# A change to a kernel

A Trainium2 kernel in raw Bass for eight cores. Each change is traced through the code before it is run; then its result is given, and at the end why.

## The inputs

From the reference program:

~~~python
D_MODEL = 1024
BATCH = 16
SEQ = 2048
DEPTH = 1
NSA_HEADS = 8
NSA_KV_HEADS = 2
NSA_GROUP = NSA_HEADS // NSA_KV_HEADS
HEAD_DIM = 64
CMP_BLOCK = 32
CMP_STRIDE = 16
CMP_HIDDEN = 256
SEL_BLOCK = 64
SEL_TOPK = 8
WINDOW = 256
WIN_QBLOCK = 128
FORCE_SCORE = 1.0e4
RET_HEADS = 4
RET_QK_DIM = 64
RET_V_DIM = 128
RET_CHUNK = 128
D_FF = 4 * D_MODEL
ROPE_THETA = 10000.0
EPS = 1e-6
NEG_INF = -1.0e30
NSA_Q_DIM = NSA_HEADS * HEAD_DIM
NSA_KV_DIM = NSA_KV_HEADS * HEAD_DIM
NSA_GATE_DIM = 3 * NSA_HEADS
RET_QK_WIDTH = RET_HEADS * RET_QK_DIM
RET_V_WIDTH = RET_HEADS * RET_V_DIM
MIX_WIDTH = NSA_Q_DIM + RET_V_WIDTH
IN_SIZES = [NSA_Q_DIM, NSA_KV_DIM, NSA_KV_DIM, NSA_KV_DIM, NSA_KV_DIM, NSA_KV_DIM, NSA_KV_DIM,
            NSA_GATE_DIM, RET_QK_WIDTH, RET_QK_WIDTH, RET_V_WIDTH, RET_V_WIDTH]
IN_WIDTH = sum(IN_SIZES)
def setup_inputs(seed: int = 0) -> dict:
    key = jax.random.key(seed)
    ks = jax.random.split(key, 16)
    nrm = lambda k, shape, s: jax.random.normal(k, shape, jnp.float32) * s
    L = DEPTH
    return {
        "x": nrm(ks[0], (BATCH, SEQ, D_MODEL), 1.0),
        "ln1_w": 1.0 + nrm(ks[1], (L, D_MODEL), 0.02),
        "w_in": nrm(ks[2], (L, D_MODEL, IN_WIDTH), D_MODEL ** -0.5),
        "q_norm_w": 1.0 + nrm(ks[3], (L, HEAD_DIM), 0.02),
        "k_norm_w": 1.0 + nrm(ks[4], (L, 3, HEAD_DIM), 0.02),
        "cmp_pe_k": nrm(ks[5], (L, CMP_BLOCK, HEAD_DIM), 0.02),
        "cmp_pe_v": nrm(ks[6], (L, CMP_BLOCK, HEAD_DIM), 0.02),
        "cmp_wk1": nrm(ks[7], (L, CMP_BLOCK * HEAD_DIM, CMP_HIDDEN), (CMP_BLOCK * HEAD_DIM) ** -0.5),
        "cmp_wk2": nrm(ks[8], (L, CMP_HIDDEN, HEAD_DIM), CMP_HIDDEN ** -0.5),
        "cmp_wv1": nrm(ks[9], (L, CMP_BLOCK * HEAD_DIM, CMP_HIDDEN), (CMP_BLOCK * HEAD_DIM) ** -0.5),
        "cmp_wv2": nrm(ks[10], (L, CMP_HIDDEN, HEAD_DIM), CMP_HIDDEN ** -0.5),
        "ret_norm_w": 1.0 + nrm(ks[11], (L, RET_HEADS, RET_V_DIM), 0.02),
        "w_out": nrm(ks[12], (L, MIX_WIDTH, D_MODEL), MIX_WIDTH ** -0.5),
        "ln2_w": 1.0 + nrm(ks[13], (L, D_MODEL), 0.02),
        "w_up": nrm(ks[14], (L, D_MODEL, D_FF), D_MODEL ** -0.5),
        "w_down": nrm(ks[15], (L, D_FF, D_MODEL), D_FF ** -0.5),
    }
~~~

## The kernel

This version passes the check below. Parts that the changes do not touch are left out, as marked.

~~~python
from contextlib import ExitStack
import numpy as np
import concourse.bass as bass
import concourse.mybir as mybir
from concourse.bass_utils import run_bass_kernel_spmd
F32 = mybir.dt.float32
BF16 = mybir.dt.bfloat16
ALU = mybir.AluOpType
AF = mybir.ActivationFunctionType
NEG = -30000.0
S = 2048
D = 1024
CH = 512
# ... lines 14 to 30 left out
    half = 32
    inv = (10000.0 ** (-np.arange(half, dtype=np.float32) / half)).astype(np.float32)
    ang = np.arange(S, dtype=np.float32)[:, None] * inv[None, :]
    cos = np.cos(ang).astype(np.float32).T
    sin = np.sin(ang).astype(np.float32).T
# ... lines 36 to 48 left out
    cs = np.arange(127) * 16
# ... lines 50 to 77 left out
def build(NB=2, NCH=NCH_FULL, consts=None):
    nc = bass.Bass("TRN2", target_bir_lowering=False)
    gamma_c = consts["_gamma_c"]
    NT = NB * NCH
    def din(name, shape):
        return nc.dram_tensor(name, list(shape), F32, kind="ExternalInput").ap()
    x_d = din("x", [NB, S, D])
# ... lines 85 to 98 left out
    cd = {k: din(k, v.shape) for k, v in consts.items() if not k.startswith("_")}
    kept_d = nc.dram_tensor("kept", [26, 128, 4096], BF16, kind="Internal").ap()
    out_d = nc.dram_tensor("out", [NB, S, D], F32, kind="ExternalOutput").ap()
    pe, act, dve, pool, sp = nc.tensor, nc.scalar, nc.vector, nc.gpsimd, nc.sync
    with ExitStack() as es:
        def sb(name, shape, dt=F32):
            return es.enter_context(nc.sbuf_tensor("sb_" + name, list(shape), dt))[:]
# ... lines 106 to 113 stand in the diff
        ovl = sb("ovl", [128, 33], BF16)
        selbias = sb("selbias", [128, 16, 32], F32)
        dmatp = sb("dmatp", [128, 4, 128], F32)
# ... lines 117 to 140 left out
        xh = sb("xh", [128, 4, D], F32)
        tokb = sb("tokb", [128, 4, D], BF16)
        T8 = [sb(f"T8_{i}", [128, 8, CH], BF16) for i in range(2)]
        QT = sb("QT", [96, 8, CH], BF16)
        rqxT = sb("rqxT", [64, 4, CH], BF16)
        rkT = sb("rkT", [64, 4, CH], BF16)
        kz = sb("kz", [128, 4, 64], BF16)
        rv = sb("rv", [128, 4, 512], BF16)
# ... lines 149 to 151 left out
        ss = sb("ss", [128, 8 * NT], F32)
        rstd = sb("rstd", [128, 8 * NT], F32)
        sqb = [sb(f"sqb{i}", [128, CH], BF16) for i in range(2)]
# ... lines 155 to 162 stand in the diff
        HT = sb("HT", [128, 2, 64], BF16)
        score = sb("score", [128, 4, 32], F32)
# ... lines 165 to 167 left out
        mneg = sb("mneg", [128, 4, 96], BF16)
        rd = [sb(f"rd{i}", [128, 4], F32) for i in range(2)]
# ... lines 170 to 176 stand in the diff
        stv = sb("stv", [128, 4], F32)
        actT = [sb(f"actT{i}", [128, 4, CH], BF16) for i in range(2)]
        relu_t = sb("relu_t", [128, CH], F32)
# ... lines 180 to 186 stand in the diff
                 "ws_in0", "ws_in1", "ws_in2", "ws_in3", "kept_in0", "kept_in1", "kept_in2", "kept_in3",
                 "kept_out0", "kept_out1", "kept_out2", "kept_out3"]
        sems = {nm: es.enter_context(nc.semaphore(nm)) for nm in names}
        count = dict.fromkeys(names, 0)
        tok = {}
        def up(name, by=1):
            count[name] += by
# ... lines 194 to 215 stand in the diff
        WCOL = [0] * 4 + [1, 2, 3] + [None] * 4
        def rope_dst(n, i):
            t0 = (n % NCH) * CH
# ... lines 219 to 229 left out
        def attention_order(n):
            ci = n % NCH
            pieces = [("ret", n, s, p) for s in range(4) for p in range(9)][::-1]
            pend = []
            pushed = 0
            for g in range(2):
                for stage in ("c", "w", "s"):
                    kts = {"c": [0], "w": list(range(max(0, 4 * ci - 2), 4 * ci + 4)),
                           "s": list(range(4 * ci + 4))}[stage]
                    for r in range(4):
                        for kt in kts:
                            yield (stage + "_score", n, g, r, kt)
                            pend.append((stage, g, r, kt, kt == kts[0], kt == kts[-1]))
                            pushed += 1
                            final = stage == "s" and r == 3 and kt == kts[-1]
                            flush = final or (stage != "s" and r == 3 and kt == kts[-1])
                            while len(pend) > (0 if flush else 2):
                                stg, g_, r_, kt_, first, last = pend.pop(0)
                                yield (stg + "_pv", n, g_, r_, kt_, first, last)
                                if last:
                                    yield ("branch", n, g_, r_, stg)
                                    if pieces:
                                        yield pieces.pop()
                            if pushed % 3 == 0 and pieces:
                                yield pieces.pop()
                    if stage == "c":
                        yield ("topk", n, g)
                    if stage == "w":
                        yield ("maskT", n, g)
# ... lines 259 to 276 stand in the diff
                        yield ("vc", n)
# ... lines 278 to 283 stand in the diff
                            yield ("wfree", (n, "S2"))
                    if k >= 11:
                        yield ("rv", n, 2 * (k - 11))
                        yield ("rv", n, 2 * (k - 11) + 1)
# ... lines 288 to 293 stand in the diff
                for kv in range(2):
                    if n == 0:
                        yield ("bias", kv)
                    yield ("cmp1", n, kv)
# ... lines 298 to 304 stand in the diff
                    yield ("wout", n, t)
                    if t == 3:
# ... lines 307 to 335 stand in the diff
                kind = st[0]
                if kind == "init":
                    pe.wait_ge(*tok["ident"])
                    pe.wait_ge(*tok["init"])
                elif kind == "consts":
                    pe.wait_ge(*tok["const", 0])
# ... lines 342 to 347 stand in the diff
                        if what == "m":
                            pe.wait_ge(*tok["ret_out", n, t])
                        pe.wait_ge(*evac[b])
# ... lines 351 to 360 stand in the diff
                        b = k % 3
                        w = wslot((n, KEY[k]), "p (kc n) -> p kc n", kc=8)
                        if k in (0, 4, 5, 7):
                            pe.wait_ge(*tok["w", (n, KEY[k])])
                        if k == 0:
                            for t in range(4):
                                pe.wait_ge(*tok["feat", n, "x", t])
# ... lines 368 to 490 left out
                elif kind in ("c_score", "w_score", "s_score"):
# ... lines 492 to 506 left out
                    elif kind == "w_score":
# ... lines 508 to 516 left out
                        if qb == dg + 2:
                            mm = pe.matmul(bank[b][:, qb * 128:(qb + 1) * 128], ident, trigt, start=False, stop=True,
                                           skip_group_check=True)
                    else:
                        dg = kt - 4 * ci
# ... lines 522 to 526 left out
                        if dg >= 0:
                            mm = pe.matmul(bank[b][:, dg * 128:(dg + 1) * 128], ident, trile, start=False, stop=True,
                                           skip_group_check=True)
# ... lines 530 to 532 left out
                elif kind in ("c_pv", "w_pv", "s_pv"):
                    _, n, g, r, kt, first, last = st
# ... lines 535 to 541 stand in the diff
                    pe.wait_ge(*tok["exp", (n, g, r, kt), kind[0]])
# ... lines 543 to 569 left out
                elif kind == "ret":
                    _, n, s, p = st
                    ts_ = slice(s * 128, (s + 1) * 128)
                    if p == 0:
                        b = ring("A")
                        if s == 0:
                            pe.wait_ge(*tok["roped", n, 10])
                        pe.wait_ge(*evac[b])
                        for hr in range(4):
                            mm = pe.transpose(bankh[b][:, hr * 64:(hr + 1) * 64], rkT[:, hr, ts_], ident[0:64, 0:64])
# ... lines 580 to 591 stand in the diff
                        pe.wait_ge(*tok["state_bf", n, s])
                        pe.wait_ge(*tok["rv_rows", n, s])
# ... lines 594 to 600 stand in the diff
                        mm.then_inc(*up("pe_ret"))
                        tok["y", n, s] = b, at("pe_ret")
                    elif p == 4:
                        b = ring("A")
                        pe.wait_ge(*tok["kz", n, s])
                        pe.wait_ge(*evac[b])
                        for hr in range(4):
                            hs = slice(hr * 128, (hr + 1) * 128)
                            mm = pe.matmul(bank[b][0:64, hs], kz[:, hr, :], rv[:, s, hs], start=hr == 0, stop=hr == 3,
                                           skip_group_check=True)
                        mm.then_inc(*up("pe_ret"))
                        tok["kv_new", n, s] = b, at("pe_ret")
                elif kind == "wout":
# ... lines 614 to 627 stand in the diff
                        tok["wlast", (n, f"O{nh}")] = at("pe_wout")
                elif kind == "up":
                    _, n, fc, fs = st
                    w = wslot((n, "U", fc), "p (kc n) -> p kc n", kc=8)
                    b = ring("A")
                    if fs == 0:
                        pe.wait_ge(*tok["w", (n, "U", fc)])
                    if fc == 0 and fs == 0:
                        for t in range(4):
                            pe.wait_ge(*tok["feat", n, "h", t])
                    pe.wait_ge(*evac[b])
                    for kc in range(8):
                        mm = pe.matmul(bank[b], w[:, kc, fs * 128:(fs + 1) * 128], T8[1][:, kc, :],
                                       start=kc == 0, stop=kc == 7, skip_group_check=True)
                    mm.then_inc(*up("pe_up"))
                    tok["up", n, fc, fs] = b, at("pe_up")
                    tok["wlast", (n, "U", fc)] = at("pe_up")
# ... lines 645 to 651 stand in the diff
                    pe.wait_ge(*evac[b])
                    for fs in range(4):
                        mm = pe.matmul(bank[b], actT[fc % 2][:, fs, t * 128:(t + 1) * 128],
                                       w[:, fs, nh * 512:(nh + 1) * 512], start=fs == 0, stop=fs == 3,
                                       skip_group_check=True)
# ... lines 657 to 660 left out
        def act_program():
            slots = 0
            for st in order():
# ... lines 664 to 669 left out
                elif kind == "ln":
                    _, n, what, t = st
                    col = 8 * n + (4 if what == "h" else 0) + t
                    src = xs if what == "x" and n > 0 else xh[:, t, :]
                    if what == "h":
                        act.wait_ge(*tok["res", n, t])
                    elif n > 0:
# ... lines 677 to 685 stand in the diff
                                   scale=1.0 / D).then_inc(*up("act_ln"))
                    act.wait_ge(*at("act_ln"))
                    act.activation(rstd[:, col:col + 1], rstd[:, col:col + 1], AF.Exp,
                                   scale=-0.5).then_inc(*up("act_ln"))
                    tok["rs1", n, what, t] = at("act_ln")
                elif kind == "T" and st[2] == "m":
                    _, n, what, t = st
# ... lines 693 to 699 stand in the diff
                elif kind == "proj":
                    _, n, k = st
                    if k < NTASK and WCOL[k] is not None:
                        b, ready = tok["proj", n, k]
                        act.wait_ge(*ready)
                        act.activation(sqb[k % 2], bank[b], AF.Square).then_inc(*up("act_proj"))
# ... lines 706 to 832 left out
        def dve_program():
            chains = 0
            for st in order():
# ... lines 836 to 854 left out
                elif kind == "tail":
                    _, n = st
                    if n % NCH == 0:
# ... lines 858 to 860 left out
                        dve.memset(vcw, 0.0).then_inc(*up("dve_proj"))
                        tok["state_bf", n, 0] = at("dve_proj")
                    else:
# ... lines 864 to 868 left out
                        c.then_inc(*up("dve_proj"))
                    tok["tail", n] = at("dve_proj")
                elif kind == "ln":
                    _, n, what, t = st
# ... lines 873 to 879 stand in the diff
                    lnw, dst = (lnw1, T8[0]) if what == "x" else (lnw2, T8[1])
                    for half in range(2):
                        b, ready = tok["T", n, what, t, half]
                        dve.wait_ge(*ready)
                        dve.tensor_tensor(dst[:, half * 4:(half + 1) * 4, t * 128:(t + 1) * 128],
                                          bankh[b][:, 0:512].rearrange("p (j q) -> p j q", j=4),
                                          lnw[:, half * 4:(half + 1) * 4].unsqueeze(2).broadcast_to([128, 4, 128]),
                                          ALU.mult).then_inc(*up("dve_ln"))
                        evac[b] = tok["feat", n, what, t] = at("dve_ln")
                elif kind == "rope_norm":
                    _, n, j = st
                    if 0 <= j < NTASK and WCOL[j] is not None:
                        b, _ready = tok["proj", n, j]
                        dve.wait_ge(*tok["rs", n, j])
                        dve.scalar_tensor_tensor(qnb[j % 3], bank[b], qkw[:, WCOL[j]:WCOL[j] + 1], rstd_t[j % 2],
                                                 ALU.mult, ALU.mult).then_inc(*up("dve_proj"))
                        evac[b] = tok["qn", n, j] = at("dve_proj")
# ... lines 897 to 911 stand in the diff
                            dve.tensor_tensor(u, u, v, ALU.add).then_inc(*up("dve_proj"))
                            dve.wait_ge(*at("dve_proj"))
                            for dst, r0 in rope_dst(n, i):
# ... lines 915 to 921 left out
                        a.then_inc(*up("dve_proj"))
# ... lines 923 to 987 left out
                elif kind == "topk":
# ... lines 989 to 999 left out
                    dve.tensor_scalar(mneg[:, :, 64:96], sctmp, -NEG, NEG, ALU.mult, ALU.add).then_inc(*up("dve_topk"))
                    tok["mneg", n, g] = at("dve_topk")
                elif kind == "ret":
                    _, n, s, p = st
                    y = ysb[s % 2]
                    if p == 0:
                        b, ready = tok["kzT", n, s]
                        dve.wait_ge(*ready)
                        dve.tensor_tensor(kz, bankh[b][:, 0:256].rearrange("p (h d) -> p h d", h=4),
# ... lines 1009 to 1020 stand in the diff
                        dve.wait_ge(*at("dve_ret"))
                        dve.tensor_tensor(stv, stm, stm, ALU.mult).then_inc(*up("dve_ret"))
                        dve.wait_ge(*at("dve_ret"))
                        dve.scalar_tensor_tensor(stv, st1[:, n, s, 4:8], 1.0 / 128, stv, ALU.mult,
                                                 ALU.subtract).then_inc(*up("dve_ret"))
                        tok["var", n, s] = at("dve_ret")
                    elif p == 4:
                        b, ready = tok["kv_new", n, s]
                        dve.wait_ge(*ready)
# ... lines 1030 to 1033 left out
                        a.then_inc(*up("dve_ret"))
# ... lines 1035 to 1037 left out
                        dve.scalar_tensor_tensor(st2, stm, -1.0, stv, ALU.mult, ALU.mult).then_inc(*up("dve_ret"))
                        tok["yscale", n, s] = at("dve_ret")
                    elif p == 8:
# ... lines 1041 to 1045 left out
                        dve.tensor_tensor(tokb[:, s, 512:1024].rearrange("p (h v) -> p h v", h=4), y,
                                          rgs[:, s, :].rearrange("p (h v) -> p h v", h=4),
                                          ALU.mult).then_inc(*up("dve_ret"))
                        tok["ret_out", n, s] = tok["ysb_read", s % 2] = at("dve_ret")
                elif kind == "wout":
                    _, n, t = st
                    dve.wait_ge(*tok["x", n, t])
                    for nh in range(2):
                        b, ready = tok["wout", n, t, nh]
                        dst = xh[:, t, nh * 512:(nh + 1) * 512]
                        dve.wait_ge(*ready)
                        dve.tensor_tensor(dst, dst, bank[b], ALU.add).then_inc(*up("dve_res"))
                        evac[b] = tok["res", n, t] = tok["added", t, nh] = at("dve_res")
                elif kind == "down":
                    _, n, fc, t, nh = st
                    b, ready = tok["down", n, fc, t, nh]
                    dst = xh[:, t, nh * 512:(nh + 1) * 512]
# ... lines 1063 to 1069 stand in the diff
        def pool_program():
            def load(i):
                key = keys[i]
                slot = WS[i % 4]
# ... lines 1074 to 1076 left out
                if kind == "S1":
                    pool.dma_start(wslot(key, "p (kc n) -> p kc n", kc=8), cols(w_in_d, 512, 768)).then_inc(*up(name, 16))
# ... lines 1079 to 1097 left out
            for st in order():
                kind = st[0]
                if kind == "load":
                    pool.dma_start(ident, cd["c_ident"]).then_inc(*up("ident_in", 16))
                    tok["ident"] = at("ident_in")
                    load(0)
                    for dst, key in ((rt, "c_rt"), (onesb, "c_ones"), (cmpmask, "c_cmpmask"),
                                     (trile, "c_trile"), (trigt, "c_trigt"), (ovl, "c_ovl")):
                        pool.dma_start(dst, cd[key]).then_inc(*up("const_sw", 16))
                    for g in range(2):
                        pool.dma_start(ksT[64:96, g, :], cd["c_E"]).then_inc(*up("const_sw", 16))
                    pool.dma_start(pek, pek_d).then_inc(*up("const_sw", 16))
                    pool.dma_start(pev, pev_d).then_inc(*up("const_sw", 16))
                    pool.dma_start(wg, cols(w_in_d, 1280, 1304)).then_inc(*up("const_sw", 16))
                    pool.dma_start(wk2, wk2_d.rearrange("(mh p) d -> p mh d", p=128)).then_inc(*up("const_sw", 16))
                    pool.dma_start(wv2, wv2_d.rearrange("(mh p) d -> p mh d", p=128)).then_inc(*up("const_sw", 16))
                    tok["const", 0] = at("const_sw")
                    for i in range(1, 4):
# ... lines 1116 to 1143 stand in the diff
                        sp.dma_start(dst, src).then_inc(*up("const_in", 16))
                    tok["const", 1] = at("const_in")
# ... lines 1146 to 1184 stand in the diff
            for program in programs:
                next(program)
# ... lines 1187 to 1214 left out
    for ci in range(cores):
# ... lines 1216 to 1219 left out
def kernel(**inputs):
# ... lines 1221 to 1224 left out
    NB = 2
# ... lines 1226 to 1230 left out
~~~

## The check

Each version is built for the chip and then run in the instruction-level simulator with its race detector on. The run must end, and the outputs must be finite and agree with the reference within bounds. A version can fail by a data race, a semaphore race, a deadlock, NaN or inf, wrong values, a read of memory that it has not written, or a refusal by the build. The simulator fills memory that was never written with NaN and refuses most reads of bytes that still belong to an earlier tile. The race detector takes semaphore waits and drains, with what follows from them, as order. Queue order serves between TensorE's matmuls and transposes, except in the row-tile case below; on another engine it does not order a compute instruction's write after an earlier compute instruction's read, whatever the distance. It also counts as data races, when nothing orders them, two engines on one PSUM bank and 32-partition quadrant, reads included; two matmuls from different row tiles of one tiling mode into one bank and quadrant; and two Pool instructions in which different Q7 cores both read or both write the same 16 partitions, the cores being counted from each operand's start partition. A wait on an engine's compute instruction covers its earlier compute instructions. Most reads of SBUF or PSUM bytes last written under another tensor's name are refused, padding included.

## Change 1, to the kernel above

~~~diff
--- before.py
+++ after.py
@@ -106,8 +106,7 @@
         ident = sb("ident", [128, 128], BF16)
         rt = sb("rt", [128, 128], BF16)
         onesb = sb("onesb", [128, 128], BF16)
-        cos = sb("cos", [128, S], F32)
-        sin = sb("sin", [128, S], F32)
+        cs = sb("cs", [128, 2, CH], F32)
         cmpmask = sb("cmpmask", [128, S], BF16)
         trile = sb("trile", [128, 128], BF16)
         trigt = sb("trigt", [128, 128], BF16)
@@ -155,8 +154,10 @@
         rstd_t = [sb(f"rstd_t{i}", [128, CH], F32) for i in range(2)]
         qnb = [sb(f"qnb{i}", [128, CH], BF16) for i in range(3)]
         xs = sb("xs", [128, D], F32)
-        t1 = [xs[:, i * CH:(i + 1) * CH] for i in range(2)]
-        ysb = [xs[:, i * 512:(i + 1) * 512].rearrange("p (h v) -> p h v", h=4) for i in range(2)]
+        tokx = sb("tokx", [128, 2, D], BF16)
+        t1y = sb("t1y", [128, 2 * CH], F32)
+        t1 = [t1y[:, i * CH:(i + 1) * CH] for i in range(2)]
+        ysb = [t1y[:, i * 512:(i + 1) * 512].rearrange("p (h v) -> p h v", h=4) for i in range(2)]
         t2 = [sb(f"t2_{i}", [128, CH], F32) for i in range(2)]
         ysq = sb("ysq", [128, 4, 128], BF16)
         PT = [sb(f"PT{i}", [128, CH], BF16) for i in range(4)]
@@ -170,7 +171,7 @@
         rdi = [sb(f"rdi{i}", [128, 4], F32) for i in range(2)]
         ff = [sb(f"ff{i}", [128, 4], F32) for i in range(2)]
         otmp = sb("otmp", [128, 4, 64], F32)
-        innb = [sb(f"innb{i}", [128, 128], BF16) for i in range(4)]
+        innb = sb("innb", [128, 4, 128], BF16)
         st1 = sb("st1", [128, NT, 4, 8], F32)
         st2 = sb("st2", [128, 4], F32)
         stm = sb("stm", [128, 4], F32)
@@ -180,7 +181,7 @@
         WS = [sb(f"WS{i}", [128, 4096], BF16) for i in range(4)]
         bank = [es.enter_context(nc.psum_tensor(f"pb{i}", [128, 512], F32))[:] for i in range(8)]
         bankh = [b.bitcast(BF16) for b in bank]
-        names = ["const_in", "const_sw", "dve_init", "ident_in", "lnw1_in", "x_in0", "x_in1", "x_in2", "x_in3", "xs_in", "x_out",
+        names = ["const_in", "const_sw", "dve_init", "ident_in", "lnw1_in", "x_in0", "x_in1", "x_in2", "x_in3", "xs_in", "x_out0", "x_out1", "x_out2", "x_out3", "cs_in",
                  "pe_ln", "pe_proj", "pe_cmp", "pe_score", "pe_pv", "pe_ret", "pe_wout", "pe_up", "pe_down",
                  "act_ln", "act_proj", "act_cmp", "act_exp", "act_mask", "act_ret", "act_mix", "act_up",
                  "dve_ln", "dve_proj", "dve_cmp", "dve_branch", "dve_topk", "dve_ret", "dve_res",
@@ -194,22 +195,29 @@
             return sems[name], by
         def at(name):
             return sems[name], count[name]
+        def ffn_keys(n):
+            return [(n, "U", 0)] + [k for fc in range(8) for k in ([(n, "U", fc + 1)] if fc < 7 else []) + [(n, "D", fc)]]
         keys = []
         for n in range(NT):
-            keys += [(n, k) for k in ("S0", "S1", "S2", "S3", "S4", "S5", "CK", "CV", "O0", "O1")]
-            for fc in range(8):
-                keys += [(n, "U", fc), (n, "D", fc)]
+            keys += [(n, k) for k in ("S0", "S1", "S2", "S3", "S4", "S5", "CK", "CV")]
+            keys += ffn_keys(n - 1) if n > 0 else []
+            keys += [(n, "O0"), (n, "O1")]
+        keys += ffn_keys(NT - 1)
         item = {k: i for i, k in enumerate(keys)}
-        PER = 26
+        place = {}
+        for k in keys:
+            place.setdefault(k[1:], len(place))
+        fresh = [keys.index((0,) + k[1:]) == i for i, k in enumerate(keys)]
         def width(i):
             return 2048 if keys[i][1] == "S1" else 4096
         def wslot(key, pattern, **kw):
             return WS[item[key] % 4][:, 0:width(item[key])].rearrange(pattern, **kw)
         evac = [None] * 8
-        turn = {"A": 0, "B": 0}
+        BANKS = {"A": (0, 1, 2, 3), "acc": (4, 5), "down": (6, 7), "wout": (4, 5, 6, 7)}
+        turn = dict.fromkeys(BANKS, 0)
         def ring(which):
             turn[which] += 1
-            return (turn[which] - 1) % 5 if which == "A" else 5 + (turn[which] - 1) % 3
+            return BANKS[which][(turn[which] - 1) % len(BANKS[which])]
         NTASK = 11
         KEY = ["S0"] * 4 + ["S1"] + ["S2"] * 2 + ["S3"] * 4
         COL = [0, 128, 256, 384, 0, 0, 256, 0, 128, 256, 384]
@@ -259,18 +267,65 @@
             yield ("mix", n)
             while pieces:
                 yield pieces.pop()
+        def dense_order(n):
+            for fc in range(8):
+                if n > 0:
+                    if fc == 0:
+                        for fs in range(4):
+                            yield ("up", n - 1, 0, fs), 2
+                        yield ("wfree", (n - 1, "U", 0)), 0
+                    if fc < 7:
+                        for fs in range(4):
+                            yield ("up", n - 1, fc + 1, fs), 2
+                        yield ("wfree", (n - 1, "U", fc + 1)), 0
+                if n + 1 < NT:
+                    if 2 <= fc <= 5:
+                        yield ("T", n + 1, "x", fc - 2), 1
+                    if 1 <= fc <= 4:
+                        yield ("ln", n + 1, "x", fc - 1), 1
+                    if fc <= 3:
+                        yield ("xs", n + 1, fc), 0
+                if n > 0:
+                    for t in range(4):
+                        for nh in range(2):
+                            yield ("down", n - 1, fc, t, nh), 1
+                        if fc == 7:
+                            yield ("store", n - 1, t), 0
+                    yield ("wfree", (n - 1, "D", fc)), 0
+        def weight(st, ci):
+            if st[0] in ("c_score", "s_score"):
+                return 4.5 - (max(0, st[4] - 4 * ci) if st[0] == "s_score" else 0)
+            if st[0] == "w_score":
+                dg = st[4] - 4 * ci
+                return min(3, dg + 2) - max(0, dg) + 1.5
+            return {"ret": 2, "topk": 8, "maskT": 6}.get(st[0], 0)
+        def merged(n):
+            attention = list(attention_order(n))
+            dense = list(dense_order(n))
+            all_a = sum(weight(st, n % NCH) for st in attention)
+            all_d = sum(w for _, w in dense)
+            done_a = done_d = 0
+            at_ = 0
+            for st in attention:
+                yield st
+                done_a += weight(st, n % NCH)
+                while at_ < len(dense) and done_d * all_a * 0.95 <= done_a * all_d:
+                    yield dense[at_][0]
+                    done_d += dense[at_][1]
+                    at_ += 1
+            for st, _ in dense[at_:]:
+                yield st
         def order():
             yield ("load",)
             yield ("init",)
+            for t in range(5):
+                if t > 0:
+                    yield ("T", 0, "x", t - 1)
+                if t < 4:
+                    yield ("ln", 0, "x", t)
+            yield ("consts",)
             for n in range(NT):
-                yield ("xload", n)
                 yield ("tail", n)
-                if n == 0:
-                    for t in range(4):
-                        yield ("ln", 0, "x", t)
-                    for t in range(4):
-                        yield ("T", 0, "x", t)
-                    yield ("consts",)
                 for k in range(NTASK + 2):
                     yield ("proj", n, k)
                     if k == 4:
@@ -278,6 +333,8 @@
                     if k in (3, 4, 10):
                         yield ("wfree", (n, KEY[k]))
                     yield ("rope_norm", n, k - 1)
+                    if n > 0 and 3 <= k < 7:
+                        yield ("T", n - 1, "h", k - 3)
                     if 7 <= k < 11:
                         yield ("kvg", n, k - 7)
                         if k == 10:
@@ -288,6 +345,7 @@
                         if k == 12:
                             yield ("wfree", (n, "S4"))
                     yield ("rope", n, k - 2)
+                yield ("cosload", n + 1)
                 for t in range(4):
                     yield ("rg", n, t)
                 yield ("wfree", (n, "S5"))
@@ -298,7 +356,7 @@
                     yield ("wfree", (n, "CK" if kv == 0 else "CV"))
                     yield ("cmp2", n, kv)
                 yield ("cmp3", n)
-                yield from attention_order(n)
+                yield from merged(n)
                 for t in range(4):
                     yield ("T", n, "m", t)
                 for t in range(4):
@@ -307,29 +365,10 @@
                         yield ("wfree", (n, "O0"))
                         yield ("wfree", (n, "O1"))
                     yield ("ln", n, "h", t)
-                    if t >= 1:
-                        yield ("T", n, "h", t - 1)
-                yield ("T", n, "h", 3)
-                for fs in range(4):
-                    yield ("up", n, 0, fs)
-                yield ("wfree", (n, "U", 0))
-                for fc in range(8):
-                    if fc < 7:
-                        for fs in range(4):
-                            yield ("up", n, fc + 1, fs)
-                        yield ("wfree", (n, "U", fc + 1))
-                    if n + 1 < NT:
-                        if 2 <= fc <= 5:
-                            yield ("T", n + 1, "x", fc - 2)
-                        if 1 <= fc <= 4:
-                            yield ("ln", n + 1, "x", fc - 1)
-                        if fc <= 3:
-                            yield ("xs", n + 1, fc)
-                    for t in range(4):
-                        for nh in range(2):
-                            yield ("down", n, fc, t, nh)
-                    yield ("wfree", (n, "D", fc))
-                yield ("store", n)
+            for t in range(4):
+                yield ("T", NT - 1, "h", t)
+            for st, _ in dense_order(NT):
+                yield st
             yield ("end",)
         def pe_program():
             for st in order():
@@ -342,6 +381,7 @@
                     pe.wait_ge(*tok["const", 1])
                 elif kind == "T":
                     _, n, what, t = st
+                    rows = tokx[:, t % 2, :] if what == "x" else tokb[:, t, :]
                     for half in range(2):
                         b = ring("A")
                         pe.wait_ge(*tok["rows", n, what, t])
@@ -351,10 +391,10 @@
                         for j in range(4):
                             kc = half * 4 + j
                             mm = pe.transpose(bankh[b][:, j * 128:(j + 1) * 128],
-                                              tokb[:, t, kc * 128:(kc + 1) * 128], ident)
+                                              rows[:, kc * 128:(kc + 1) * 128], ident)
                         mm.then_inc(*up("pe_ln"))
                         tok["T", n, what, t, half] = b, at("pe_ln")
-                        tok["rows_read", t] = at("pe_ln")
+                        tok["rows_read", t % 2 if what == "x" else 2 + t] = at("pe_ln")
                 elif kind == "proj":
                     _, n, k = st
                     if k < NTASK:
@@ -535,7 +575,7 @@
                     slot, lo, hi = tok["PT", (n, g, r, kt), kind[0]]
                     pt = PT[slot]
                     if first:
-                        tok["acc", n, g, r] = ring("B")
+                        tok["acc", n, g, r] = ring("acc")
                     b = tok["acc", n, g, r]
                     o3 = bank[b][:, 0:260].rearrange("p (q e) -> p q e", q=4)
                     v = {"c_pv": vcmp_aug[:, g, 0:65], "w_pv": vw_aug[:, kt, g, 0:65], "s_pv": vs_aug[:, kt, g, 0:65]}
@@ -580,12 +620,13 @@
                         mm.then_inc(*up("pe_ret"))
                         tok["kzT", n, s] = b, at("pe_ret")
                     elif p == 1:
+                        b = ring("A")
+                        pe.wait_ge(*evac[b])
                         for hr in range(4):
-                            b = ring("A")
-                            pe.wait_ge(*evac[b])
-                            pe.matmul(bank[b][:, 0:128], rkT[:, hr, ts_], rqxT[:, hr, ts_], start=True, stop=True,
-                                      skip_group_check=True).then_inc(*up("pe_ret"))
-                            tok["inner", n, s, hr] = b, at("pe_ret")
+                            mm = pe.matmul(bank[b][:, hr * 128:(hr + 1) * 128], rkT[:, hr, ts_], rqxT[:, hr, ts_],
+                                           start=hr == 0, stop=hr == 3, skip_group_check=True)
+                        mm.then_inc(*up("pe_ret"))
+                        tok["inner", n, s] = b, at("pe_ret")
                     elif p == 2:
                         b = ring("A")
                         pe.wait_ge(*tok["innb", n, s])
@@ -594,7 +635,7 @@
                         pe.wait_ge(*evac[b])
                         for hr in range(4):
                             hs = slice(hr * 128, (hr + 1) * 128)
-                            pe.matmul(bank[b][:, hs], innb[hr], rv[:, s, hs], start=hr == 0, stop=False,
+                            pe.matmul(bank[b][:, hs], innb[:, hr, :], rv[:, s, hs], start=hr == 0, stop=False,
                                       skip_group_check=True)
                             mm = pe.matmul(bank[b][:, hs], rqxT[:, hr, ts_], state_bf[:, hr, :], start=False,
                                            stop=hr == 3, skip_group_check=True)
@@ -614,14 +655,14 @@
                     _, n, t = st
                     for nh in range(2):
                         w = wslot((n, f"O{nh}"), "p (kc n) -> p kc n", kc=8)
-                        b = ring("B")
+                        b = ring("wout")
                         if t == 0:
                             pe.wait_ge(*tok["w", (n, f"O{nh}")])
                         if nh == 0:
                             pe.wait_ge(*tok["feat", n, "m", t])
                         pe.wait_ge(*evac[b])
                         for kc in range(8):
-                            mm = pe.matmul(bank[b], T8[0][:, kc, t * 128:(t + 1) * 128], w[:, kc, :],
+                            mm = pe.matmul(bank[b], T8[1][:, kc, t * 128:(t + 1) * 128], w[:, kc, :],
                                            start=kc == 0, stop=kc == 7, skip_group_check=True)
                         mm.then_inc(*up("pe_wout"))
                         tok["wout", n, t, nh] = b, at("pe_wout")
@@ -645,7 +686,7 @@
                 elif kind == "down":
                     _, n, fc, t, nh = st
                     w = wslot((n, "D", fc), "p (fs n) -> p fs n", fs=4)
-                    b = ring("B")
+                    b = ring("down")
                     if t == 0 and nh == 0:
                         pe.wait_ge(*tok["w", (n, "D", fc)])
                         pe.wait_ge(*tok["actT", n, fc])
@@ -677,9 +718,10 @@
                         act.wait_ge(*tok["xs", n, t])
                     else:
                         act.wait_ge(*tok["x", n, t])
-                    if ("rows_read", t) in tok:
-                        act.wait_ge(*tok["rows_read", t])
-                    act.activation(tokb[:, t, :], src, AF.Square,
+                    slot = t % 2 if what == "x" else 2 + t
+                    if ("rows_read", slot) in tok:
+                        act.wait_ge(*tok["rows_read", slot])
+                    act.activation(tokx[:, t % 2, :] if what == "x" else tokb[:, t, :], src, AF.Square,
                                    accum_out=ss[:, col:col + 1]).then_inc(*up("act_ln"))
                     act.wait_ge(*at("act_ln"))
                     act.activation(rstd[:, col:col + 1], ss[:, col:col + 1], AF.Ln, bias=epsb,
@@ -693,7 +735,7 @@
                     for half in range(2):
                         b, ready = tok["T", n, what, t, half]
                         act.wait_ge(*ready)
-                        act.activation(T8[0][:, half * 4:(half + 1) * 4, t * 128:(t + 1) * 128],
+                        act.activation(T8[1][:, half * 4:(half + 1) * 4, t * 128:(t + 1) * 128],
                                        bankh[b][:, 0:512].rearrange("p (j q) -> p j q", j=4),
                                        AF.Copy).then_inc(*up("act_mix"))
                         evac[b] = tok["feat", n, what, t] = at("act_mix")
@@ -873,7 +915,7 @@
                     col = 8 * n + (4 if what == "h" else 0) + t
                     src = xs if what == "x" and n > 0 else xh[:, t, :]
                     dve.wait_ge(*tok["rs1", n, what, t])
-                    dve.tensor_scalar(tokb[:, t, :], src, rstd[:, col:col + 1], None, ALU.mult).then_inc(*up("dve_ln"))
+                    dve.tensor_scalar(tokx[:, t % 2, :] if what == "x" else tokb[:, t, :], src, rstd[:, col:col + 1], None, ALU.mult).then_inc(*up("dve_ln"))
                     tok["rows", n, what, t] = at("dve_ln")
                 elif kind == "T" and st[2] != "m":
                     _, n, what, t = st
@@ -897,15 +939,16 @@
                 elif kind == "rope":
                     _, n, i = st
                     if 0 <= i < NTASK:
-                        t0 = (n % NCH) * CH
                         b, ready = tok["rot", n, i]
                         u, v = t1[i % 2], t2[i % 2]
                         if i >= 2:
                             dve.wait_ge(*tok["roped", n, i - 2])
                         dve.wait_ge(*tok["qn", n, i])
-                        dve.tensor_tensor(u, qnb[i % 3], cos[:, t0:t0 + CH], ALU.mult)
+                        if i == 0:
+                            dve.wait_ge(*tok["cs", n])
+                        dve.tensor_tensor(u, qnb[i % 3], cs[:, 0, :], ALU.mult)
                         dve.wait_ge(*ready)
-                        dve.tensor_tensor(v, bank[b], sin[:, t0:t0 + CH], ALU.mult).then_inc(*up("dve_proj"))
+                        dve.tensor_tensor(v, bank[b], cs[:, 1, :], ALU.mult).then_inc(*up("dve_proj"))
                         evac[b] = at("dve_proj")
                         dve.wait_ge(*at("dve_proj"))
                         if i in (7, 8):
@@ -1009,12 +1052,11 @@
                                           zeta8.unsqueeze(2).broadcast_to([128, 4, 64]), ALU.mult).then_inc(*up("dve_ret"))
                         evac[b] = tok["kz", n, s] = at("dve_ret")
                     elif p == 1:
-                        for hr in range(4):
-                            b, ready = tok["inner", n, s, hr]
-                            dve.wait_ge(*ready)
-                            dve.tensor_tensor(innb[hr], bank[b][:, 0:128], dmatp[:, hr, :],
-                                              ALU.mult).then_inc(*up("dve_ret"))
-                            evac[b] = tok["innb", n, s] = at("dve_ret")
+                        b, ready = tok["inner", n, s]
+                        dve.wait_ge(*ready)
+                        dve.tensor_tensor(innb, bank[b].rearrange("p (h q) -> p h q", h=4), dmatp,
+                                          ALU.mult).then_inc(*up("dve_ret"))
+                        evac[b] = tok["innb", n, s] = at("dve_ret")
                     elif p == 3:
                         dve.wait_ge(*tok["stats", n, s])
                         dve.tensor_scalar(stm, st1[:, n, s, 0:4], 1.0 / 128, None, ALU.mult).then_inc(*up("dve_ret"))
@@ -1063,7 +1105,7 @@
                     dve.wait_ge(*ready)
                     dve.wait_ge(*tok["added", t, nh])
                     dve.tensor_tensor(dst, dst, bank[b], ALU.add).then_inc(*up("dve_res"))
-                    evac[b] = tok["added", t, nh] = tok["done", n] = at("dve_res")
+                    evac[b] = tok["added", t, nh] = tok["done", n, t] = at("dve_res")
                 yield
         def cols(w, a, b):
             return w[:, a:b].rearrange("(kc p) n -> p kc n", p=128)
@@ -1116,28 +1158,36 @@
                         load(i)
                 elif kind == "wfree":
                     i = item[st[1]] + 4
-                    if i < PER:
+                    if i < len(keys) and fresh[i]:
                         pool.wait_ge(*tok["wlast", st[1]])
-                        pool.wait_ge(*tok["kept", i - 4])
+                        if fresh[i - 4]:
+                            pool.wait_ge(*tok["kept", i - 4])
                         load(i)
                 yield
         def sp_program():
-            def xload(n):
-                for t in range(4):
-                    r0 = (n % NCH) * CH + t * 128
-                    sp.dma_start(xh[:, t, :], x_d[n // NCH, r0:r0 + 128, :]).then_inc(*up(f"x_in{t}", 16))
-                    tok["x", n, t] = at(f"x_in{t}")
-            def keep(j):
-                sp.wait_ge(*tok["w", keys[j]])
-                sp.dma_start(kept_d[j, :, 0:width(j)], WS[j % 4][:, 0:width(j)]).then_inc(*up(f"kept_out{j % 4}", 16))
-                tok["kept", j] = at(f"kept_out{j % 4}")
+            def xload(n, t):
+                r0 = (n % NCH) * CH + t * 128
+                sp.dma_start(xh[:, t, :], x_d[n // NCH, r0:r0 + 128, :]).then_inc(*up(f"x_in{t}", 16))
+                tok["x", n, t] = at(f"x_in{t}")
+            def cosload(n):
+                t0 = (n % NCH) * CH
+                sp.dma_start(cs[:, 0, :], cd["c_cos"][:, t0:t0 + CH]).then_inc(*up("cs_in", 16))
+                sp.dma_start(cs[:, 1, :], cd["c_sin"][:, t0:t0 + CH]).then_inc(*up("cs_in", 16))
+                tok["cs", n] = at("cs_in")
+            def keep(i):
+                sp.wait_ge(*tok["w", keys[i]])
+                sp.dma_start(kept_d[place[keys[i][1:]], :, 0:width(i)],
+                             WS[i % 4][:, 0:width(i)]).then_inc(*up(f"kept_out{i % 4}", 16))
+                tok["kept", i] = at(f"kept_out{i % 4}")
             for st in order():
                 kind = st[0]
                 if kind == "load":
                     sp.dma_start(lnw1, lnw1_d).then_inc(*up("lnw1_in", 16))
                     tok["lnw1"] = at("lnw1_in")
-                    xload(0)
-                    for dst, src in ((cos, cd["c_cos"]), (sin, cd["c_sin"]), (selbias, cd["c_selbias"]),
+                    for t in range(4):
+                        xload(0, t)
+                    cosload(0)
+                    for dst, src in ((selbias, cd["c_selbias"]),
                                      (dmatp, cd["c_dmatp"]), (zeta8, cd["c_zeta8"]), (xit, cd["c_xi"]),
                                      (lnw2, lnw2_d), (qkw, qkw_d),
                                      (retw, retw_d.broadcast_to([128, 512]))):
@@ -1146,39 +1196,46 @@
                 elif kind == "consts":
                     for j in range(2):
                         keep(j)
-                elif kind == "xload":
+                elif kind == "cosload":
                     _, n = st
-                    if n > 0:
-                        sp.wait_ge(*tok["stored", n - 1])
-                        xload(n)
+                    if n < NT:
+                        sp.wait_ge(*tok["roped", n - 1, NTASK - 1])
+                        cosload(n)
                 elif kind == "xs":
                     _, n, t = st
                     r0 = (n % NCH) * CH + t * 128
-                    sp.wait_ge(*(tok["rows", n, "x", t - 1] if t else tok["ret_out", n - 1, 3]))
+                    if t > 0:
+                        sp.wait_ge(*tok["rows", n, "x", t - 1])
+                    elif n > 1:
+                        sp.wait_ge(*tok["rows", n - 1, "x", 3])
                     sp.dma_start(xs, x_d[n // NCH, r0:r0 + 128, :]).then_inc(*up("xs_in", 16))
                     tok["xs", n, t] = at("xs_in")
                 elif kind == "wfree":
-                    j = item[st[1]] + 2
-                    if j < PER:
-                        keep(j)
-                    i = item[st[1]] + 4
-                    j = i % PER
-                    if PER <= i < len(keys):
+                    i = item[st[1]] + 2
+                    if i < len(keys) and fresh[i]:
+                        keep(i)
+                    i += 2
+                    if i < len(keys) and not fresh[i]:
                         sp.wait_ge(*tok["wlast", st[1]])
-                        sp.wait_ge(*tok["kept", j])
-                        if i - 4 < PER:
+                        sp.wait_ge(*tok["kept", keys.index((0,) + keys[i][1:])])
+                        if fresh[i - 4]:
                             sp.wait_ge(*tok["kept", i - 4])
-                        sp.dma_start(WS[i % 4][:, 0:width(i)], kept_d[j, :, 0:width(i)]).then_inc(*up(f"kept_in{i % 4}", 16))
+                        sp.dma_start(WS[i % 4][:, 0:width(i)], kept_d[place[keys[i][1:]], :, 0:width(i)]
+                                     ).then_inc(*up(f"kept_in{i % 4}", 16))
                         tok["w", keys[i]] = at(f"kept_in{i % 4}")
                 elif kind == "store":
-                    _, n = st
-                    t0 = (n % NCH) * CH
-                    sp.wait_ge(*tok["done", n])
-                    sp.dma_start(out_d[n // NCH, t0:t0 + CH, :].rearrange("(t p) d -> p t d", p=128), xh
-                                 ).then_inc(*up("x_out", 16))
-                    tok["stored", n] = at("x_out")
+                    _, n, t = st
+                    r0 = (n % NCH) * CH + t * 128
+                    sp.wait_ge(*tok["done", n, t])
+                    sp.dma_start(out_d[n // NCH, r0:r0 + 128, :], xh[:, t, :]).then_inc(*up(f"x_out{t}", 16))
+                    tok["stored", n, t] = at(f"x_out{t}")
+                    if n + 1 < NT:
+                        for q in ([t - 1] if t > 0 else []) + ([3] if t == 3 else []):
+                            sp.wait_ge(*tok["stored", n, q])
+                            xload(n + 1, q)
                 elif kind == "end":
-                    sp.wait_ge(*at("x_out"))
+                    for t in range(4):
+                        sp.wait_ge(*at(f"x_out{t}"))
                 yield
         programs = [pe_program(), act_program(), dve_program(), pool_program(), sp_program()]
         for _ in order():
~~~

### Trace

1. Hunks in order.
   - `cos`/`sin` become `cs` [128,2,512].
   - New `tokx` and `t1y`; `t1`/`ysb` move off `xs`; `innb` becomes one tensor.
   - Semaphores `x_out0..3` and `cs_in`.
   - `keys`, `place` and `fresh` are rebuilt. Ring A goes from banks 0-4 to 0-3; acc is 4,5; down 6,7; wout 4-7.
   - `dense_order`/`merged` put tile n-1's FFN and the x norm of n+1 into the attention of tile n. `("T", n - 1, "h", k - 3)` goes into the proj loop at k=3..6.
   - `cosload` is added. T, ln and wout use `tokx` or `T8[1]`. `ret` p 1 uses one bank.
   - Store and xload go row tile by row tile; the weight reload follows `fresh`/`place`.

2. Space. Per partition, 16 KiB of cos/sin leave; `cs` 4, `tokx` 4 and `t1y` 4 KiB arrive, and `innb` stays at 1 KiB. The total falls.

3. `cs`. Could the next tile's load overwrite it too soon? `cosload(n)` follows `sp.wait_ge(*tok["roped", n - 1, NTASK - 1])`, a DVE instruction after all 11 ropes' reads. `cs_in` rises by 32 per tile, and DVE waits for the full count at i=0, so both halves have landed. The next pair is issued only after roped 10, so no two tiles' loads share the count. This closes.

4. `t1y`. Rope i=0 of tile n+1 overwrites `ysb` of tile n. DVE first does `dve.wait_ge(*tok["qn", n, i])`, its own later instruction, which covers the p 8 reads of `y`. The writers of `ysb` are in lines left out; PE's p 0 waits `roped n,10` before any y exists.

5. `tokx`. Startup runs ln0, T0, ln1, T1, ln2. ln2 reuses slot 0 and waits `rows_read` 0, set by T0. In dense order fc=2 yields T0 then ln1, and fc=3 yields T1 then ln2, so the slot has been read there too. `tokb` uses keys 2+t, set by T m before ln h. Distinct keys, no stale slot.

6. `xs`. For t>0 SP waits `rows n,x,t-1`, which follows the ACT Square through `rs1`. At t=0 of n=1 nothing has used `xs`; at n=2 it waits `rows 1,x,3`. Ordered.

7. `T8`. T x of n+1 writes `T8[0]` through DVE after a PE transpose issued behind every proj and rg read of tile n, so DVE's wait on `tok["T"...]` covers those reads. T m's ACT write to `T8[1]` likewise waits a transpose behind all `up` matmuls. `up` waits the four `feat h`, and wout waits `feat m`.

8. `xh`. `store(n-1,t)` waits `done n-1,t`, last set by down fc=7, nh=1. At t=1 SP waits stored 0 and loads x of tile n into row tile 0; at t=3 it loads 2 and 3. All four `x` tokens exist before `wout n`, which waits them. Each `x_out{t}` has one store in flight. Closed by `stored`.

9. Weights. For n=0 the keys are S0..CV, O0, O1 at 0-9; tile 1's S0 is 10, not fresh, reloaded at wfree of item 6 after `kept 0`. FFN keys go U0, U1, D0, U2, D1, and dense order frees them in that order. `place` has 10+16=26 entries, the size of `kept`. A fresh load waits `wlast`, and `kept` where the old occupant was fresh. This closes.

10. `innb`. Four 128-column groups share one bank: hr=0 starts it, and the others have `start=False` on cleared bits in disjoint columns. As the Trainium skill's PSUM page states, such a matmul overwrites where the bit is clear. One DVE read of 512 columns evacuates the bank. Legal.

11. Rings acc, down and wout. down's evac is set in the same order item, and acc's branch comes just after the last pv. wout reuses 4-7 behind `evac[b]`. Nothing open is seen in these.

12. T h inside proj. proj takes `b = k % 3`, a fixed bank, not the ring. The bank is read by ACT, `act.activation(sqb[k % 2], bank[b], AF.Square)`, and by DVE in `rope_norm` j=k. `evac[b]` is set only there, in iteration k+1. In iteration k the order is `proj k`, `rope_norm k-1`, then T h, which takes `ring("A")` twice from banks 0-3. Can T take the bank that proj k has just filled?

13. Live banks are proj 3: 0; proj 4: 1; proj 5: 2; proj 6: 0. The printed loop shows no ring call between the four Ts (the PE bodies of `rope_norm`, `rope` and the gate are left out), so from start s the pairs are s,s+1; s+2,s+3; and again.
    - s=0: k=3 takes 0,1, hitting bank 0.
    - s=1: k=3 takes 1,2; k=4 takes 3,0, where proj 3 is already evacuated; k=5 takes 1,2, hitting bank 2.
    - s=2: k=3 takes 2,3; k=4 takes 0,1, hitting bank 1.
    - s=3: k=3 takes 3,0, hitting bank 0.

    Every start collides.

14. Does `pe.wait_ge(*evac[b])` close it? At that moment `evac[b]` holds the token of an earlier tenant, already evacuated before proj k wrote the bank, so the wait passes. T's other wait, `rows n-1,h,t`, belongs to the previous tile's ln. `rope_norm k-1` on PE can concern only the Square of k-1. No printed wait makes the transpose follow the Square of k.

15. Consequence. At n=1 PE writes transposes into a bank that ACT is reading or still has to read, with nothing between them. Per the Trainium skill's PSUM page a TensorE write against a ScalarE read of one bank and quadrant also collides. Later DVE would take transposed rows as q or k, which is wrong values, but the unordered pair is met first. Before the change T h stood after wout, outside the proj loop, so this overlap is new.

16. Weighing. Steps 2 to 11 close. Steps 12 to 15 give a PE write against an ACT read of PSUM, for every ring phase, in the first tile with n>0. The one reservation is possible ring calls in omitted lines. The forecast is a data race in the proj phase of tile 1.

Verdict before the run: it fails with a data race (chance of passing: 9 in 100).

### Result

The version failed with a data race.

~~~text
PsumBankConflict: PSUM bank conflict (core 0): Activation READ(pb2) and the earlier PE WRITE(pb2) both use PSUM bank 2, partitions 0-31, and nothing orders them: the earlier instruction is PE instruction #1120 and engine Activation is only synchronized with PE instructions through #1115.
Prior Instruction I-2890 :  PE Matmult out=[dt.bfloat16@pb2_set+384:[[1024, 128], [1, 128]]] in=[dt.bfloat16@sb_ident_set:[[128, 128], [1, 128]], dt.bfloat16@sb_tokb_set+2432:[[4096, 128], [1, 128]]] start_tensor_calc=True stop_tensor_calc=True is_transpose=True tile_size=(128, 128) tile_position=(0, 0)  update:S[pe_ln]++1
Current Instruction I-2874 : ACT Activation out=[dt.bfloat16@sb_sqb1_set:[[512, 128], [1, 512]]] in=[dt.float32@pb2_set:[[512, 128], [1, 512]], 0, 1, 0] func=ActivationFunctionType.Square  update:S[act_proj]++1
~~~

## Trying a fix

Steps 12 to 15 found it. I-2890 reads sb_tokb at 2432 = 2 * 1024 + 384: t=2, half 0, so k=5. It writes pb2, the bank of proj 5, whose Square into sqb1 is unordered. The four T h must leave the span of `b = k % 3`.

~~~diff
--- before.py
+++ after.py
@@ -334,6 +334,4 @@
                         yield ("wfree", (n, KEY[k]))
                     yield ("rope_norm", n, k - 1)
-                    if n > 0 and 3 <= k < 7:
-                        yield ("T", n - 1, "h", k - 3)
                     if 7 <= k < 11:
                         yield ("kvg", n, k - 7)
@@ -347,4 +345,7 @@
                     yield ("rope", n, k - 2)
                 yield ("cosload", n + 1)
+                if n > 0:
+                    for t in range(4):
+                        yield ("T", n - 1, "h", t)
                 for t in range(4):
                     yield ("rg", n, t)
~~~

After the loop every proj bank has its `rope_norm` token in `evac`, so ring A's wait covers both readers. `up` of tile n-1 still comes later, in `merged(n)`, and `tokb` and `T8[1]` keep their contents until then as far as printed lines show. No buffer or count changes. The risks are left-out bodies of kvg or rv that touch `tokb`, and a second fault in the merged attention. Passing is more likely than not. Chance of passing: 76 in 100.

The patched version passed the check.

The pass confirms that moving the four T h behind the projection loop removes the conflict; the patched version was not run on a chip. It is a cure, giving up T h's overlap with projections. "every proj bank has its `rope_norm` token" is not shown by the print: `WCOL` is `None` for k=7 to 10, so the last tenants' tokens rest on left-out lines. "must leave" is too strong: a bank whose `evac[b]` already names the current tenant would serve.

## Why change 1 failed

The deciding rule is in the message: two engines on one PSUM bank and quadrant need an order between them. `pe.wait_ge(*evac[b])` is sure to give it only once `evac[b]` names the current tenant. At k=5 the wait on `evac[2]` still named an earlier tenant's token, and no other wait ordered the transpose after the Square.

The passing kernel before had the same fixed banks, and its ring A, then banks 0-4, also covered them, but T h stood after wout, outside the projection loop. The Trainium skill's PSUM page makes such accesses a hardware error when they meet in time, and the code lets the transpose overwrite the projection before it is read, so results on a chip can be wrong too.

The trace in hindsight. Steps 12 to 14 decided it, and for the reported pair they hold. Step 13 rested on left-out PE bodies, and its list of them misses `("vc", n)`, which the order yields at k=4 before T h. Half 0 of t=2 in bank 2 means s=2 if nothing else draws from the ring, which also puts k=4's second half on bank 1. That the message names k=5 does not contradict this. Steps 14 and 15 pass over one path to the Square. At k=4, with s=2, the first half waits `evac[0]`, the token of `qn` 3, and DVE waited `rs` 3 before it. If ACT sets `rs` 3 in its left-out `rope_norm` body, as is likely, that comes after the Square of 4 and orders it; DVE's later read of bank 1 still comes after the overwrite. The tile number is not in the message, so "at n=1" is likely rather than shown. The places closed in steps 2 to 11 stand unchanged in the patched version, which passed.

To carry over. When work using a rotating PSUM ring is moved into a loop that picks banks by a fixed formula, check that each bank's evacuation token is already the current tenant's at the moment the ring hands it out, or that another wait orders the new write after all of that tenant's reads.
